# A change to a kernel

A Trainium2 kernel in Tile for eight cores. Each change is traced through the code before it is run; then its result is given, and at the end why.

## The inputs

From the reference program:

~~~python
D_MODEL = 1024
BATCH = 1
SEQ = 1024
DEPTH = 2
CHUNK = 64
N_META = 16
HEAD_DIM = 64
N_GROUPS = 4
GROUP_W = D_MODEL // N_GROUPS
MIX_W = N_GROUPS * GROUP_W
CONV_K = 3
SWA_HEADS = GROUP_W // HEAD_DIM
SWA_KV_HEADS = SWA_HEADS // 2
SWA_GQA = SWA_HEADS // SWA_KV_HEADS
SWA_WINDOW = 128
SWA_WIN_CHUNKS = SWA_WINDOW // CHUNK
ROPE_THETA = 500000.0
ROPE_DIMS = HEAD_DIM // 4
RET_HEADS = GROUP_W // HEAD_DIM
RET_THETA = 10000.0
RET_EPS = 1e-6
RWKV_HEADS = GROUP_W // HEAD_DIM
DECAY_LORA = 32
A_LORA = 32
V_LORA = 32
G_LORA = 64
RWKV_GN_EPS = 64e-5
D_FF = 256 * round(8 * D_MODEL / 3 / 256)
LN_EPS = 1e-5
ALPHA = (2 * DEPTH) ** 0.25
BETA = (8 * DEPTH) ** -0.25
CONV_P = 3 * GROUP_W
SWA_P = SWA_HEADS * HEAD_DIM + 2 * SWA_KV_HEADS * HEAD_DIM
RET_P = 4 * GROUP_W
RWKV_SIZES = (GROUP_W, GROUP_W, GROUP_W, DECAY_LORA, A_LORA, G_LORA)
RWKV_P = sum(RWKV_SIZES)
IN_SIZES = (CONV_P, SWA_P, RET_P, RWKV_P)
IN_P = sum(IN_SIZES)
~~~

The reference program's inputs, by name, type and shape, before any split over the cores:

~~~text
x: bfloat16 [1, 1024, 1024]
meta_tokens: bfloat16 [16, 1024]
ln_in_g: bfloat16 [1024]
ln_in_b: bfloat16 [1024]
w_in: bfloat16 [2, 1024, 3200]
conv_w: bfloat16 [2, 3, 256]
swa_sinks: bfloat16 [2, 4]
rwkv_mu: bfloat16 [2, 896]
rwkv_w0: bfloat16 [2, 256]
rwkv_w_up: bfloat16 [2, 32, 256]
rwkv_a0: bfloat16 [2, 256]
rwkv_a_up: bfloat16 [2, 32, 256]
rwkv_g_up: bfloat16 [2, 64, 256]
rwkv_k_k: bfloat16 [2, 256]
rwkv_k_a: bfloat16 [2, 256]
rwkv_r_k: bfloat16 [2, 4, 64]
rwkv_gn_w: bfloat16 [2, 256]
rwkv_gn_b: bfloat16 [2, 256]
rwkv_v0: bfloat16 [1, 256]
rwkv_v_down: bfloat16 [1, 256, 32]
rwkv_v_up: bfloat16 [1, 32, 256]
w_out: bfloat16 [2, 1024, 1024]
ln1_g: bfloat16 [2, 1024]
ln1_b: bfloat16 [2, 1024]
ffn_w_up: bfloat16 [2, 1024, 5632]
ffn_conv_w: bfloat16 [2, 3, 5632]
ffn_w_down: bfloat16 [2, 2816, 1024]
ln2_g: bfloat16 [2, 1024]
ln2_b: bfloat16 [2, 1024]
~~~

## The kernel

This version passes the check below. Parts that the changes do not touch are left out, as marked.

~~~python
import ml_dtypes
import numpy as np
import concourse.bass as bass
from concourse import mybir
BF = mybir.dt.bfloat16
F32 = mybir.dt.float32
AF = mybir.ActivationFunctionType
OP = mybir.AluOpType
AX = mybir.AxisListType
DBG = None
NT = 144
PF = 16
ALPHA = 4.0 ** 0.25
GROUPS = [list(range(8))]
LEVELS = (4, 8, 16, 32, 64)
NEG = -1e30
RING = 10
DECAY = -float(np.exp(-0.5)) * 0.5
def input_shard_spec():
    return {}
def _gammas():
    return 1.0 - 2.0 ** (-5.0 - np.arange(4, dtype=np.float64))
def _pack(parts):
    off, cols = {}, []
    pos = 0
    for name, a in parts:
        a = np.asarray(a, np.float32).reshape(128, -1)
        off[name] = (pos, a.shape[1])
        pos += a.shape[1]
        cols.append(a)
    return off, np.concatenate(cols, axis=1)
def _const_table():
    i = np.arange(128)[:, None]
    t = np.arange(128)[None, :]
    parts = [("ident", np.eye(128))]
    parts.append(("m2", np.concatenate([(i < t), (i <= t)], axis=1)))
    lv = []
    for s in LEVELS:
        lv.append((t // (2 * s) == i // (2 * s)) & (t // s > i // s))
    parts.append(("lv", np.concatenate(lv, axis=1)))
    parts.append(("n4t", (i // 4 == t // 4) & (i < t)))
    parts.append(("n4n", (i // 4 == t // 4) & (i > t)))
    bo = (i // 64 == t // 64).astype(np.float32)
    parts.append(("bones", bo))
    parts.append(("bmean", bo / 64.0))
    parts.append(("cent", np.eye(128) - bo / 64.0))
    parts.append(("lmean", np.full((128, 128), 1.0 / 1024.0)))
    parts.append(("id2", np.concatenate([np.eye(64), np.eye(64)], axis=0)))
    ra = np.zeros((128, 128))
    rr = np.zeros((128, 128))
    for h in range(2):
        for f in range(8):
            ra[64 * h + f + 8, 64 * h + f] = -1.0
            ra[64 * h + f, 64 * h + f + 8] = 1.0
        for f in range(32):
            rr[64 * h + f + 32, 64 * h + f] = -1.0
            rr[64 * h + f, 64 * h + f + 32] = 1.0
    parts.append(("rota", ra))
    parts.append(("rotr", rr))
    sw = np.zeros((128, 128))
    sw[(np.arange(128) + 64) % 128, np.arange(128)] = 1.0
    parts.append(("swap", sw))
    g = _gammas()
    rm = np.zeros((128, 2, 2, 128))
    for p in range(2):
        for j in range(2):
            rm[:, p, j, :] = np.where(t >= i, g[2 * j + p] ** np.maximum(t - i, 0), 0.0) * 0.125
    parts.append(("retmask", rm))
    kd = np.zeros((128, 2, NT))
    qd = np.zeros((128, 2, NT))
    for p in range(2):
        for j in range(2):
            gg = g[2 * j + p]
            kd[64 * p:64 * p + 64, j, :PF] = gg ** (15 - np.arange(PF)) * 0.125
            kd[64 * p:64 * p + 64, j, PF:] = gg ** (127 - np.arange(128)) * 0.125
            qd[64 * p:64 * p + 64, j, PF:] = gg ** (1 + np.arange(128))
    parts.append(("kdec", kd))
    parts.append(("qdec", qd))
    m2m = np.zeros((128, 2, 32))
    rmm = np.zeros((128, 2, 32))
    for r in range(32):
        for c in range(32):
            if r // 16 == c // 16:
                a, b = r % 16, c % 16
                m2m[r, 0, c] = a < b
                m2m[r, 1, c] = a <= b
                for p in range(2):
                    rmm[r, p, c] = (g[2 * (r // 16) + p] ** (b - a) if b >= a else 0.0) * 0.125
    n4m = np.zeros((128, 2, 32))
    n4m[:32, 1] = (i[:32] // 4 == t[:, :32] // 4) & (i[:32] < t[:, :32])
    n4m[:32, 0] = (i[:32] // 4 == t[:, :32] // 4) & (i[:32] > t[:, :32])
    parts.append(("n4m", n4m))
    m5 = np.zeros((128, 5, 32))
    for q in range(5):
        m5[:, q] = m2m[:, (0, 0, 1, 0, 1)[q]]
    parts.append(("m5", m5))
    parts.append(("retmm", rmm))
    return _pack(parts)
def _core_tables():
    g = _gammas()
    tabs, smalls = [], []
    inv_a = 1.0 / (500000.0 ** (np.arange(0, 16, 2, dtype=np.float64) / 16))
    inv_r = 1.0 / (10000.0 ** (np.arange(0, 64, 2, dtype=np.float64) / 64))
    for c in range(8):
        pos = np.arange(NT) + 128 * c
        ca = np.ones((128, NT))
        sa = np.zeros((128, NT))
        cr = np.zeros((128, NT))
        sr = np.zeros((128, NT))
        for h in range(2):
            for f in range(16):
                ca[64 * h + f] = np.cos(pos * inv_a[f % 8])
                sa[64 * h + f] = np.sin(pos * inv_a[f % 8])
            for f in range(64):
                cr[64 * h + f] = np.cos(pos * inv_r[f % 32])
                sr[64 * h + f] = np.sin(pos * inv_r[f % 32])
        mask = np.full((128, 256), NEG)
        mask[:, :16] = 0.0
        if c > 0:
            mask[:64, 64:128] = 0.0
        mask[:, 128:192] = 0.0
        mask[64:, 192:256] = 0.0
        off, tab = _pack([("mask", mask), ("cosa", ca), ("sina", sa), ("cosr", cr), ("sinr", sr)])
        tabs.append(tab)
        rc = np.zeros((128, 2, 9))
        for p in range(2):
            for j in range(2):
                gg = g[2 * j + p]
                for s in range(8):
                    if s < c:
                        rc[64 * p:64 * p + 64, j, s] = gg ** (128 * (c - 1 - s))
                rc[64 * p:64 * p + 64, j, 8] = gg ** (128 * c)
        bm = np.zeros((128, 2))
        bm[0:16, 0] = 1.0
        bm[16:32, 1] = 1.0
        m0 = np.full((128, 1), 1.0 if c == 0 else 0.0)
        soff, sm = _pack([("m0", m0), ("m1", 1.0 - m0), ("rc", rc), ("bm", bm),
                          ("eps", np.full((128, 1), 1e-5)), ("epsr", np.full((128, 1), 1e-6)),
                          ("epsg", np.full((128, 1), 64e-5)),
                          ("kb", np.full((128, 1), 0.5 * np.log(65536.0) + np.log(0.5)))])
        smalls.append(sm)
    return off, np.stack(tabs), soff, np.stack(smalls)
def kernel(tc, ins, outs):
    nc = tc.nc
    V, S, G, T = nc.vector, nc.scalar, nc.gpsimd, nc.tensor
    out = outs[0]
    coff, ctab = _const_table()
    toff, ttab, soff, stab = _core_tables()
    bf = ml_dtypes.bfloat16
    ctab_d = nc.inline_tensor(ctab.astype(bf), "ctab")
    ttab_d = nc.inline_tensor(ttab.astype(bf), "ttab")
    stab_d = nc.inline_tensor(stab.astype(np.float32), "stab")
    pid_s = nc.sync.partition_id()
    pid_v = nc.vector.partition_id()
    prev_s = (pid_s + 7) % 8
    prev_v = nc.vector.snap((pid_v + 7) % 8)
    def dep(inst, on):
        tc.add_manual_dep(inst.ins, on.ins.name, mybir.DependencyInfo(mybir.DependencyClass.Sync, mybir.DependencyReason.DATA), reason="hold")
    def after(inst, *deps):
        for d in deps:
            if d is not None:
                tc.add_manual_dep(inst.ins, d.ins.name, mybir.DependencyInfo(mybir.DependencyClass.NoSync, mybir.DependencyReason.DATA), reason="table order")
        return inst
    from contextlib import ExitStack
    with ExitStack() as es:
        cp = es.enter_context(tc.sbuf_pool(name="const", bufs=1))
        wp = es.enter_context(tc.sbuf_pool(name="wts", bufs=1))
        ap = es.enter_context(tc.sbuf_pool(name="act", bufs=1))
        pp = es.enter_context(tc.psum_pool(name="pp", bufs=1))
        NB = {"bk": 3, "bs": 2, "acc": 3}
        def bank(dt=F32, tag="bk"):
            if dt == F32:
                return pp.tile([128, 512], F32, name=tag, tag=tag, bufs=NB[tag])
            return pp.tile([128, 1024], BF, name=tag + "b", tag=tag, bufs=NB[tag])
        def abank():
            return bank(F32, "acc")[:, 0:3 * NT].rearrange("p (a t) -> p a t", t=NT)
        ALIAS = {}
        for nm in ("tw", "ta", "ss", "kn", "P_", "PX", "k2", "tv", "vdf", "rwvar", "cz"):
            ALIAS[nm] = ("f32s", 9)
        for nm in ("tg", "rtvar"):
            ALIAS[nm] = ("f32f", 2)
        for nm in ("e1", "e2", "e3", "ksq", "bk", "rkk", "bon", "rwy2", "rwrs", "v0b", "sg", "hid"):
            ALIAS[nm] = ("b16", 8)
        for nm in ("rty2", "rtrs", "rtyb", "rtyq"):
            ALIAS[nm] = ("b16f", 2)
        for nm in ("hb0", "hb1", "hb2", "h1"):
            ALIAS[nm] = ("h", 2)
        ALIAS["lns"] = ("xr2", 1)
        ALIAS["lnq"] = ("xr1", 1)
        ALIAS["ot"] = ("Sc", 1)
        ALIAS["xn"] = ("PT", 1)
        ALIAS["A2"] = ("PT", 1)
        ALIAS["xn2"] = ("sxpe", 1)
        ALIAS["rs3"] = ("rk_", 1)
        for q in range(2):
            ALIAS[f"KT{q}"] = (f"N4{q}", 1)
        ALIAS["Z_"] = ("B40", 1)
        ALIAS["R_"] = ("B41", 1)
        def at(name, shape, dt=BF, bufs=1):
            tag, bufs = ALIAS.get(name, (name, bufs))
            return ap.tile(shape, dt, name=name, tag=tag, bufs=bufs)
        def dump(name, t):
            if DBG is not None:
                DBG(nc, name, t)
        le0 = S.preload_act_table_set("natural_log_exp_and_others")
        xa_ = wp.tile([128, 4096], BF, name="wring", tag="wring", bufs=RING)
        xt = xa_[:, 0:1024]
        nc.sync.dma_start(out=xt, in_=ins["x"][0, bass.ds(pid_s * 128, 128), :])
        xm = xa_[0:32, 1024:2048]
        sm = cp.tile([128, stab.shape[2]], F32, name="sm")
        cbi = cp.tile([128, 128], BF, name="cbi")
        cb = cp.tile([128, ctab.shape[1] - 128], BF, name="cb")
        tb = cp.tile([128, ttab.shape[2]], BF, name="tb")
        lor = cp.tile([128, 2, 6, 128], BF, name="lor")
        vdn = cp.tile([128, 2, 32], BF, name="vdn")
        vup = cp.tile([32, 256], BF, name="vup")
        G.memset(lor[:], 0.0)
        ident = cbi[:]
        S.dma_start(out=cbi[:], in_=ctab_d[:, 0:128])
        nc.sync.dma_start(out=sm[:], in_=stab_d[bass.ds(pid_s, 1), :, :].rearrange("a p f -> p (a f)"))
        nc.sync.dma_start(out=xm[16:32, :], in_=ins["x"][0, bass.ds(prev_s * 128 + 112, 16), :])
        def C(name):
            o, n = coff[name]
            return ident if name == "ident" else cb[:, o - 128:o - 128 + n]
        def SM(name, k=0):
            o, n = soff[name]
            return sm[:, o + k:o + k + 1]
        def TB(name):
            o, n = toff[name]
            return tb[:, o:o + n]
# ... lines 231 to 241 left out
        def load_params(nm_, rows, eng):
# ... lines 243 to 249 left out
            pt = bank(BF, "bs")
            T.transpose(pt[:, 0:n], rt[:], ident[0:n, 0:n])
            pc = cp.tile([128, n], F32, name=f"prm{nm_}")
            V.tensor_copy(pc[:], pt[:, 0:n])
# ... lines 254 to 256 left out
        S.dma_start(out=xm[0:16, :], in_=ins["meta_tokens"][:, :])
        prm["A"] = load_params("A", rowsA, [nc.sync, S])
        def PR(l, nm, k=0, n=1):
            t, base, per = pinfo[nm]
            o = base + per * l + k
            return prm[t][:, o:o + n]
        wdma = []
        def wload(out_, in_):
            d = nc.sync.dma_start(out=out_, in_=in_)
            if len(wdma) >= 2:
                dep(d, wdma[-2])
            wdma.append(d)
        def chunk():
            return wp.tile([128, 4096], BF, name="wring", tag="wring", bufs=RING)
        class Cols:
            def __init__(self, src, lo, n, eng):
                self.parts = []
                for c0 in range(0, n, 512):
                    cw = min(512, n - c0)
                    v = chunk()[:, 0:8 * cw].rearrange("p (k n) -> p k n", k=8)
                    wload(v, src[:, :, lo + c0:lo + c0 + cw])
                    self.parts.append(v)
            def __call__(self, k, m):
                return self.parts[m // 4][:, k, 128 * (m % 4):128 * (m % 4) + 128]
        wts = []
        for l in range(2):
            w = {}
            wi = ins["w_in"][l].rearrange("(k p) n -> p k n", p=128)
            for nm, lo, n in (("r", 2304, 896), ("t", 1280, 1024), ("s", 768, 512), ("c", 0, 768)):
                w[nm] = Cols(wi, lo, n, nc.sync)
                if nm == "r" and l == 0:
                    nc.sync.dma_start(out=cb[:], in_=ctab_d[:, 128:])
                    nc.sync.dma_start(out=tb[:], in_=ttab_d[bass.ds(pid_s, 1), :, :].rearrange("a p f -> p (a f)"))
            w["o"] = Cols(ins["w_out"][l].rearrange("(k p) n -> p k n", p=128), 0, 1024, nc.sync)
            wu = ins["ffn_w_up"][l].rearrange("(k p) (u n) -> p k u n", p=128, u=2)
            wd = ins["ffn_w_down"][l].rearrange("(k p) n -> p k n", p=128)
            w["u"], w["d"] = [], []
            w["if"] = len(wdma)
            for i in range(11):
                u = chunk()[:].rearrange("p (k u n) -> p k u n", k=8, u=2)
                for hf in range(2):
                    wload(u[:, :, hf, :], wu[:, :, hf, 256 * i:256 * i + 256])
                w["u"].append(u)
                if i % 2 == 0:
                    nk = min(4, 22 - 2 * i)
                    dd = chunk()[:, 0:nk * 1024].rearrange("p (k n) -> p k n", k=nk)
                    wload(dd, wd[:, 2 * i:2 * i + nk, :])
                    w["d"].append(dd)
            wts.append(w)
        for l in range(2):
            G.dma_start(out=lor[0:32, l, 0:2, :], in_=ins["rwkv_w_up"][l].rearrange("r (j f) -> r j f", j=2))
            G.dma_start(out=lor[32:64, l, 2:4, :], in_=ins["rwkv_a_up"][l].rearrange("r (j f) -> r j f", j=2))
            G.dma_start(out=lor[64:128, l, 4:6, :], in_=ins["rwkv_g_up"][l].rearrange("r (j f) -> r j f", j=2))
        hb = at("hb0", [128, 8, NT])
        tset = {"le": le0, "th": None}
        sel = cp.tile([32, 16], BF, name="sel")
        V.tensor_scalar(sel[:], ident[0:32, 0:16], SM("m0")[0:32], None, OP.mult)
        V.scalar_tensor_tensor(sel[:], ident[0:32, 16:32], SM("m1")[0:32], sel[:], OP.mult, OP.add)
        last = None
        for src, n, c0 in ((xt, 128, PF), (xm, 32, 0)):
# ... lines 317 to 332 left out
            for k in range(8):
                if n == 128:
                    T.transpose(pt[:, 128 * k:128 * k + n], xn[0:n, 128 * k:128 * k + 128], ident)
                else:
                    T.matmul(ptf[:, 16 * k:16 * k + 16], xn[0:n, 128 * k:128 * k + 128], sel[:], start=True, stop=True)
            for k in range(8):
                if n == 128:
                    o_, i_ = hb[:, k, c0:c0 + n], pt[:, 128 * k:128 * k + n]
                else:
                    o_, i_ = hb[:, k, 0:16], ptf[:, 16 * k:16 * k + 16]
                if k % 2 == 0:
                    V.tensor_scalar(o_, i_, PR(0, "lni_g", k), PR(0, "lni_b", k), OP.mult, OP.add)
                else:
                    S.activation(o_, i_, AF.Identity, bias=PR(0, "lni_b", k), scale=PR(0, "lni_g", k))
        tset["th"] = after(S.preload_act_table_set("exp_and_others"), last)
        dump("hb0", hb)
        drv = []
        for l in range(2):
            d = cp.tile([128, 20], F32, name=f"drv{l}")
# ... lines 352 to 357 left out
        scan1 = cp.tile([128, 2, NT], F32, name="scan1")
# ... lines 359 to 362 left out
        for s in LEVELS:
            for p in range(2):
                Xz[s, p] = cp.tile([128, 2, 128], BF, name=f"Xz{s}{p}")
                G.memset(Xz[s, p][:], 0.0)
        gbd = cp.tile([128, 8, 2, 128], BF, name="gbd")
        G.memset(gbd[:], 0.0)
        sbd = cp.tile([128, 2, 2, 128], BF, name="sbd")
        G.memset(sbd[:], 0.0)
        vB = cp.tile([128, 128], BF, name="vB")
        G.memset(vB[:], 0.0)
        ka = cp.tile([128, 2, 128], BF, name="ka")
        G.memset(ka[:], 0.0)
        xs1 = cp.tile([128, 544], BF, name="xs1")
        G.memset(xs1[:], 0.0)
        u_ = cp.tile([128, 2, NT + 2], F32, name="cu")
# ... lines 378 to 381 left out
        fcw = cp.tile([128, 264], F32, name="fcw")
        pt = bank(BF, "bs")
        for q in range(4):
            T.transpose(pt[:, 66 * q:66 * q + 66], fr[:, q, :], ident[0:66, 0:66])
        V.tensor_copy(fcw[:], pt[:, 0:264])
        G.dma_start(out=vdn[:], in_=ins["rwkv_v_down"][0].rearrange("(j p) r -> p j r", p=128))
        G.dma_start(out=vup[:], in_=ins["rwkv_v_up"][0])
        V.tensor_scalar(drv[1][:, 15:17], PR(0, "v0", 0, 2), 0.5, None, OP.mult)
        snk = cp.tile([128, 8], F32, name="snk")
        snb = at("snb", [128, 8])
        G.dma_start(out=snb[:], in_=ins["swa_sinks"][:, :].flatten().partition_broadcast(128))
        V.tensor_copy(snk[:], snb[:])
        def inproj(w, tiles, hb, tag="bk", cuts=((0, NT),)):
            b = bank(F32, tag)
            bv = b[:, 0:3 * NT].rearrange("p (a t) -> p a t", t=NT)
            for c0, c1 in cuts:
                for a, m in enumerate(tiles):
                    for k in range(8):
                        T.matmul(bv[:, a, c0:c1], w(k, m), hb[:, k, c0:c1], start=(k == 0), stop=(k == 7), skip_group_check=True)
            return bv
        def bc(x, n):
            return x.unsqueeze(1).to_broadcast([x.shape[0], n, x.shape[1]])
        def v2(b):
            return b[:, 0:2 * NT].rearrange("p (a t) -> p a t", t=NT)
        vfirst = cp.tile([128, 2, NT], F32, name="vfirst")
        def halo(h, held, n):
            tl = at("tl", [128, 32], BF, 1)[:, 0:8 * n]
            V.tensor_copy(tl.rearrange("p (k t) -> p k t", t=n), h[:, :, NT - n:NT])
            rv = at("rvh", [128, 256], BF, 1)[:, 0:64 * n].rearrange("p (r f) -> p r f", r=8)
            with tc.collective(replica_groups=GROUPS, shared_outs=[rv], sems=1) as cc:
                (recv,) = cc.sems
                inc = cc.remote_dma_broadcast_einops(rv, tl, remote_sem=recv, repeat="R p t -> S p R t")
                cc.wait_inc(recv, inc, acquire=[rv])
            t1 = at("t1h", [128, 8, 4], BF, 1)[:, :, 0:n]
            got = V.tensor_scalar(t1, rv[:, bass.ds(prev_v, 1), :].rearrange("p a (k t) -> p (a k) t", t=n), SM("m1"), None, OP.mult)
# ... lines 417 to 458 left out
        def prefix(src, name):
            t = at("px_" + name, [128, 2, PF])
            (G if name in ("kr", "bt", "kt") else V).tensor_copy(t[:], src[:, :, 0:PF])
            return t[:].rearrange("p j t -> p (j t)")
        def meta_tok(src, tag):
            b = bank(BF, tag)
            bv = b[0:32, 0:128].rearrange("r (p f) -> r p f", p=2)
            T.transpose(b[0:32, 0:128], src, ident)
            return bv
        def main_tok(srcs, tag):
            b = bank(BF, tag)
            for a, (src, j) in enumerate(srcs):
                T.transpose(b[:, 128 * a:128 * a + 128], src[:, j, PF:NT], ident)
            return b
        HV = [slice(0, 64), slice(64, 128)]
        for l in range(2):
# ... lines 475 to 481 left out
            for tl in ((6, 2, 3), (0, 1), (4, 5)) if l == 0 else ((6, 4, 5), (2, 3), (0, 1)):
                bv = inproj(w["r"], tl, hb, "bk", ((PF, NT), (0, PF)) if l == 0 else ((0, NT),))
                for a, m in enumerate(tl):
                    S.activation(pr[:, m, :], bv[:, a, :], AF.Identity, scale=dv[:, m:m + 1])
# ... lines 486 to 488 left out
            def tanh(*a, **k):
                tanhs.append(after(S.activation(*a, AF.Tanh, **k), tset["th"]))
# ... lines 491 to 536 left out
            P_ = at("P_", [128, 2, NT], F32)
# ... lines 538 to 544 left out
            PX = at("PX", [128, 2, NT], F32)
# ... lines 546 to 573 left out
            for p in range(2):
                b4 = at(f"B4{p}", [128, 2, 2, 128])
                (V if p == 0 else G).tensor_tensor(b4[:].rearrange("q a j t -> q (a j) t"), N4[p][:].rearrange("q a j t -> q (a j) t"), bc(ident, 4), OP.add)
                B4.append(b4)
            a2_ = at("A2", [128, 2, 2, 2, 128])
# ... lines 579 to 600 left out
            MS = {}
# ... lines 602 to 609 left out
            def blk(x, s, e):
                return x.rearrange("q j (b e s) -> q j b e s", e=2, s=s)[:, :, :, e, :]
            for s in LEVELS:
# ... lines 613 to 625 left out
                for p in range(2):
# ... lines 627 to 629 left out
                    for j in range(2):
                        T.matmul(tv_[:, j], Xz[s, p][:, j, :], blk(Tt[p][:], s, 1)[:, j], start=True, stop=False, skip_group_check=True)
                        T.matmul(tv_[:, j], ident, blk(Tt[p][:], s, 1)[:, j], start=False, stop=True, skip_group_check=True)
                    if not last:
                        for j in range(2):
# ... lines 635 to 673 left out
            VT = at("VT", [128, 2, 128])
            KH = at("KH", [128, 2, 128])
            BH = at("BH", [128, 2, 128])
            R_ = at("R_", [128, 2, 2, 128])
# ... lines 678 to 693 left out
            G.tensor_tensor(ar[:, :, 1, 0:PF], rr[:, :, 0:PF], e3[:, :, 0:PF], OP.mult)
            arm = prefix(ar[:, :, 0, :], "ar")
            armv = ar[:, :, :, 0:PF].rearrange("q j a t -> q a j t")
            m5 = C("m5").rearrange("p (a t) -> p a t", a=5)[0:32]
            n4m = C("n4m").rearrange("p (a t) -> p a t", a=2)[0:32]
            M4 = at("M4", [32, 2, 2, 32])
            AM = at("AM", [32, 2, 4, 32])
            for p in range(2):
                sl = HV[p]
                b = bank(F32, "bs")
                bv = b[0:32, 0:160].rearrange("p (a t) -> p a t", a=5)
                T.matmul(bv[:, 0, :], arm[sl, :], btm[sl, :], start=True, stop=True)
                T.matmul(bv[:, 1:3, :], btm[sl, :], armv[sl], start=True, stop=True)
                T.matmul(bv[:, 3:5, :], ktm[sl, :], armv[sl], start=True, stop=True)
                V.tensor_tensor(M4[:, p], bv[:, 0:2, :], n4m, OP.mult)
                V.tensor_tensor(AM[:, p], bv[:, 1:5, :], m5[:, 1:5, :], OP.mult)
            MB = at("MB", [32, 2, 2, 32])
            G.tensor_tensor(MB[:].rearrange("q p a t -> q (p a) t"), M4[:].rearrange("q p a t -> q (p a) t"), bc(ident[0:32, 0:32], 4), OP.add)
            MMs = []
            for si in range(2):
# ... lines 714 to 721 left out
            MA = at("MA", [32, 2, 2, 32])
# ... lines 723 to 728 left out
            MT = at("MT", [32, 2, 2, 32], BF, 2)
            for a in range(2):
                V.tensor_tensor(MT[:, :, a], bv[:, :, a], MB[:, :, 1 - a], OP.add)
            for si in range(2):
# ... lines 733 to 736 left out
                XM = at("XM", [32, 2, 32], BF, 2)
# ... lines 738 to 745 left out
                MT = MT2
            VM = at("VM", [32, 2, 64])
            KM = at("KM", [32, 2, 2, 64])
            BM = at("BM", [32, 2, 2, 64])
# ... lines 750 to 756 left out
            RM = at("RM", [32, 2, 64])
# ... lines 758 to 762 left out
            UM = at("UM", [32, 2, 64])
# ... lines 764 to 782 left out
            def evac(dst, src, **k):
                with tc.high_priority():
                    S.activation(dst, src, AF.Identity, **k)
            bv = inproj(w["s"], [0, 1, 2], hb, "acc")
            evac(qs[:, 0:2], bv[:, 0:2], scale=0.125)
            evac(qs[:, 2], bv[:, 2])
            bv = inproj(w["s"], [3], hb, "acc")
            evac(vs_[:], bv[:, 0, :])
            for tl, dst in (((2, 3), qk[:, 2:4]), ((4, 5), vt_[:]), ((0, 1), qk[:, 0:2])):
                bv = inproj(w["t"], tl, hb, "acc")
                if tl == (0, 1):
                    evac(dst, bv[:, 0:2])
                else:
                    with tc.high_priority():
                        V.tensor_copy(dst, bv[:, 0:2])
            bv = inproj(w["t"], [6, 7], hb, "acc")
            with tc.high_priority():
                V.tensor_scalar(gc[:], bv[:, 0:2, :], -80.0, None, OP.max)
            for tl in ((0, 1, 2), (3, 4, 5)):
                bv = inproj(w["c"], tl, hb, "acc")
                evac(cbx[:, tl[0]:tl[0] + 3], bv)
            Z_ = at("Z_", [128, 2, 2, 128])
# ... lines 805 to 839 left out
            b = bank(BF, "acc")
            T.transpose(b[:, 0:128], vs_[:, PF:NT], ident)
            T.transpose(b[0:16, 128:256], vs_[:, 0:PF], ident)
            vO = at("vO", [128, 128])
            S.activation(vO[:], b[:, 0:128], AF.Identity)
# ... lines 845 to 869 left out
            VR = at("VR", [128, 2, 128])
            KR = at("KR", [128, 2, 128])
# ... lines 872 to 874 left out
            VRM = at("VRM", [32, 2, 64])
            S.activation(VRM[:], meta_tok(prefix(vt_, "vt"), "acc"), AF.Identity)
            KRM = at("KRM", [32, 2, 2, 64])
# ... lines 878 to 891 left out
            S.activation(xs1[:, 0:256], br[:, 0:256], AF.Identity)
            with tc.collective(replica_groups=GROUPS, shared_outs=[xr1[:], xr2[:]], sems=2) as cc:
                r2, r1 = cc.sems
                inc2 = cc.remote_dma_broadcast_einops(xr2[:], xs2[:].rearrange("p a j f -> p (a j f)"), remote_sem=r2, repeat="R p t -> S p R t")
                inc1 = cc.remote_dma_broadcast_einops(xr1[:], xs1[:], remote_sem=r1, repeat="R p t -> S p R t")
                cc.wait_inc(r2, inc2, acquire=[xr2[:]])
                cc.wait_inc(r1, inc1, acquire=[xr1[:]])
            V.tensor_copy(gg[:], v2(lg))
            V.tensor_tensor(ar[:, :, 1, PF:NT], rr[:, :, PF:NT], e3[:, :, PF:NT], OP.mult)
# ... lines 901 to 911 left out
            for j in range(2):
                T.matmul(qv[:, j, :], ident, ar[:, j, 1, PF:NT], start=True, stop=False, skip_group_check=True)
                for p in range(2):
                    T.matmul(qv[HV[p], j, :], Z_[:, p, j, 0:64], AT[p][:, 1, j, :], start=False, stop=True, skip_group_check=True)
            QT = at("QT", [128, 2, 128])
# ... lines 917 to 927 left out
            xv2 = xr2[:].rearrange("p r (a j f) -> p r a j f", a=3, j=2)
            with tc.high_priority():
                for c0, c1 in ((0, 2), (2, 7)):
                    got = V.tensor_copy(gbd[HV[0], c0:c1, :, HV[0]], xv2[HV[0], c0:c1, 0])
# ... lines 932 to 977 left out
                sT.append(s_)
            krp, qrp = prefix(kr_, "kr"), qr_[:, :, 0:PF]
            sTm = at("sTm", [32, 2, 32])
            rmm = C("retmm").rearrange("q (p t) -> q p t", p=2)[0:32]
            for p in range(2):
                sl = HV[p]
                b = bank(F32, "acc")
                T.matmul(b[0:32, 0:32], krp[sl, :], qrp[sl, :], start=True, stop=True)
                after(V.tensor_tensor(sTm[:, p, :], b[0:32, 0:32], rmm[:, p, :], OP.mult), got)
            G.tensor_tensor(u_[:, :, 2:NT + 2], cbx[:, 2:4, :], cbx[:, 4:6, :], OP.mult)
            cv = at("cv", [128, 3, 2, NT])
            for q in range(3):
                for j in range(2):
                    S.activation(cv[:, q, j, :], u_[:, j, q:NT + q], AF.Identity, scale=PR(l, "conv", 2 * q + j))
            G.tensor_tensor(cv[:, 0], cv[:, 0], cv[:, 1], OP.add)
            G.tensor_tensor(cv[:, 0], cv[:, 0], cv[:, 2], OP.add)
            G.tensor_tensor(ym[:, 0:2, :], cbx[:, 0:2, :], cv[:, 0], OP.mult)
            sbk = []
            for p in range(2):
                sl = HV[p]
                b = bank(F32, "bs")
                bv = b[:].rearrange("q (j k) -> q j k", j=2)
                T.matmul(bv, ident, bc(TB("mask"), 2), start=True, stop=False, skip_group_check=True)
                for j in range(2):
                    T.matmul(bv[:, j, 128:256], qs[sl, j, PF:NT], (qs[sl, 2, PF:NT] if p == j else ksw[sl, PF:NT]), start=False, stop=False, skip_group_check=True)
                sbk.append(bv)
            sink = snk[:, 4 * l:4 * l + 4].rearrange("q (j p) -> q p j", j=2)
            def softmax(s, n, name, pe, p):
                mx = at(f"{name}mx{p}", [128, 2], F32)[0:n]
                V.tensor_reduce(mx, s, AX.X, OP.max)
                V.tensor_tensor(mx, mx, sink[0:n, p], OP.max)
                nm = at(f"{name}nm{p}", [128, 2], F32)[0:n]
                V.tensor_scalar(nm, mx, -1.0, None, OP.mult)
                es_ = at(f"{name}es{p}", [128, 2], F32)[0:n]
                V.tensor_tensor(es_, sink[0:n, p], mx, OP.subtract)
                l1 = after(S.activation(es_, es_, AF.Exp), le)
                su = at(f"{name}su{p}", [128, 2], F32)[0:n]
                for j in range(2):
                    l1 = after(S.activation(pe[:, j, :], s[:, j, :], AF.Exp, bias=nm[:, j:j + 1], accum_out=su[:, j:j + 1]), le)
                V.tensor_tensor(su, su, es_, OP.add)
                V.reciprocal(su, su)
                for j in range(2):
                    V.tensor_scalar(pe[:, j, :], pe[:, j, :], su[:, j:j + 1], None, OP.mult)
                return l1
            sk4 = sink[0:16]
            mm = at("smm", [16, 2, 2], F32)
            mmf = mm[:].rearrange("q p j -> q (p j)")
            sd = at("smd", [16, 4, 17], F32)
            sms = []
            for p in range(2):
                sl = HV[p]
                b = bank(F32, "acc")
                for j in range(2):
                    T.matmul(b[0:16, 16 * j:16 * j + 16], qs[sl, j, 0:PF], (qs[sl, 2, 0:PF] if p == j else ksw[sl, 0:PF]), start=True, stop=True)
                sms.append(b[0:16, 0:32].rearrange("q (a k) -> q a k", k=16))
                after(V.tensor_reduce(mm[:, p], sms[p], AX.X, OP.max), got)
            V.tensor_tensor(mm[:], mm[:], sk4, OP.max)
            for p in range(2):
                V.tensor_tensor(sd[:, 2 * p:2 * p + 2, 0:16], sms[p], mm[:, p].unsqueeze(2).to_broadcast([16, 2, 16]), OP.subtract)
            V.tensor_tensor(sd[:, :, 16].rearrange("q (p j) -> q p j", p=2), sk4, mm[:], OP.subtract)
            exs = [after(S.activation(sd[:], sd[:], AF.Exp), le)]
            V.tensor_reduce(mmf, sd[:], AX.X, OP.add)
            V.reciprocal(mmf, mmf)
            pem = at("smpe", [16, 4, 16])
            V.tensor_tensor(pem[:], sd[:, :, 0:16], mmf.unsqueeze(2).to_broadcast([16, 4, 16]), OP.mult)
            b = bank(BF, "acc")
            for a in range(4):
                T.transpose(b[0:16, 16 * a:16 * a + 16], pem[:, a, :], ident[0:16, 0:16])
            PTm = at("PTm", [16, 2, 2, 16])
            V.tensor_copy(PTm[:].rearrange("q p j t -> q (p j t)"), b[0:16, 0:64])
            b = bank(F32, "acc")
            for p in range(2):
                for j in range(2):
                    T.matmul(b[HV[p], 16 * j:16 * j + 16], vMt[:, 64 * j:64 * j + 64], PTm[:, p, j, :], start=True, stop=True)
            S.activation(ym[:, 2:4, 0:PF], b[:, 0:32].rearrange("q (j t) -> q j t", j=2), AF.Identity)
            lo = PF - 2 if l else 0
            accs = [abank() for _ in range(3)]
            def outproj(ks, first=False, final=False):
                for b_ in range(3):
                    for k in ks:
                        for o in range(3 * b_, min(8, 3 * b_ + 3)):
                            mo = T.matmul(accs[b_][:, o % 3, lo:], w["o"](k, o), ym[:, k, lo:], start=(first and k == ks[0] and o % 3 == 0), stop=(final and k == ks[-1]), skip_group_check=True)
            def headnorm(y, eps, name, gate, held=None):
                y2 = at(name + "y2", [128, 2, NT])
                after(S.activation(y2[:], y, AF.Square), held)
                yq = at(name + "yq", [128, 2, NT])
                V.tensor_tensor(yq[:], y, gate[:], OP.mult)
                b2 = bank()
                for j in range(2):
                    T.matmul(v2(b2)[:, j, :], C("bmean"), y2[:, j, :], start=True, stop=True)
                var = at(name + "var", [128, 2, NT], F32)
                after(S.activation(var[:], v2(b2), AF.Ln, bias=eps), le)
                rs = at(name + "rs", [128, 2, NT])
                last = S.activation(rs[:], var[:], AF.Exp, scale=-0.5)
                return yq, rs, last
            with tc.high_priority():
                for j in range(2):
                    T.matmul(yv[:, j, PF:NT], sbd[:, 0, j, :], QT[:, j, :], start=False, stop=(j == 1), skip_group_check=True)
                yq, rs, ex1 = headnorm(yv, SM("epsg"), "rw", gq)
                V.tensor_tensor(yq[:], yq[:], rs[:], OP.mult)
                V.tensor_tensor(ym[:, 6:8, :], yq[:], bon[:], OP.add)
            V.tensor_copy(ka[:, :, 64:128], xr1[:, bass.ds(prev_v, 1), 256:384].rearrange("p a (h t) -> p (a h) t", h=2))
            V.tensor_copy(ka[:, :, 0:16], xr1[:, 0, 384:416].rearrange("p (h t) -> p h t", h=2))
            V.tensor_copy(vB[64:128, :], xr1[64:128, bass.ds(prev_v, 1), 416:544].rearrange("p a t -> p (a t)"))
            V.tensor_copy(vB[0:16, :], xr1[0:16, 0, 416:544])
            pe = at("sxpe", [128, 2, 2, 256])
            for p in range(2):
                sl = HV[p]
                bv = sbk[p]
                for j in range(2):
                    T.matmul(bv[:, j, 0:128], qs[sl, j, PF:NT], ka[sl, 0 if p == j else 1, 0:128], start=False, stop=(j == 1), skip_group_check=True)
                exs.append(softmax(bv, 128, "sx", pe[:, p], p))
            rc = soff["rc"][0]
            rx = xr1[:, :, 0:256].rearrange("p r (a j f) -> p r a j f", a=2, j=2)
            Sr = at("Sr", [128, 2, 8, 64], F32)
            rcv = sm[:, rc:rc + 18].rearrange("q (j s) -> q j s", j=2)
            for j in range(2):
                G.tensor_tensor(Sr[:, j, 0:7], rx[:, 0:7, 0, j, :], rcv[:, j, 0:7].unsqueeze(2).to_broadcast([128, 7, 64]), OP.mult)
            G.tensor_tensor(Sr[:, :, 7], rx[:, 0, 1], rcv[:, :, 8].unsqueeze(2).to_broadcast([128, 2, 64]), OP.mult)
            for n_ in (4, 2, 1):
                G.tensor_tensor(Sr[:, :, 0:n_], Sr[:, :, 0:n_], Sr[:, :, n_:2 * n_], OP.add)
            for p in range(2):
                sl = HV[p]
                G.tensor_copy(sbd[sl, 1, :, sl], Sr[sl, :, 0])
            br_ = bank()
            ov = v2(br_)
            for p in range(2):
                sl = HV[p]
                T.matmul(ov[sl, :, 0:PF], VRM[:, p, :], sTm[:, p, :], start=True, stop=False, skip_group_check=True)
                for j in range(2):
                    T.matmul(ov[sl, j, PF:NT], VR[:, j, sl], sT[p][:, j, :], start=False, stop=False, skip_group_check=True)
            for j in range(2):
                lo_ = after(T.matmul(ov[:, j, PF:NT], sbd[:, 1, j, :], qh2[:, j, PF:NT], start=False, stop=(j == 1), skip_group_check=True), lc)
            yq, rs, ex2 = headnorm(ov, SM("epsr"), "rt", gr, exs[-1])
            V.tensor_tensor(ym[:, 4:6, :], yq[:], rs[:], OP.mult)
            PT = at("PT", [128, 2, 2, 2, 128])
            for hf in range(2):
                b = bank(BF, "bs")
                for p in range(2):
                    for j in range(2):
                        T.transpose(b[:, 256 * p + 128 * j:256 * p + 128 * j + 128], pe[:, p, j, 128 * hf:128 * hf + 128], ident)
                if hf == 0:
                    V.tensor_copy(PT[:, hf].rearrange("q p j t -> q (p j t)"), b[:, 0:512])
                else:
                    S.activation(PT[:, hf].rearrange("q p j t -> q (p j t)"), b[:, 0:512], AF.Identity)
            bo = bank(F32, "bs")
            for p in range(2):
                sl = HV[p]
                for j in range(2):
                    js = slice(64 * j, 64 * j + 64)
                    T.matmul(bo[sl, 128 * j:128 * j + 128], vB[:, js], PT[:, 0, p, j, :], start=True, stop=False, skip_group_check=True)
                    T.matmul(bo[sl, 128 * j:128 * j + 128], vO[:, js], PT[:, 1, p, j, :], start=False, stop=True, skip_group_check=True)
            S.activation(ym[:, 2:4, PF:NT], bo[:, 0:256].rearrange("q (j t) -> q j t", j=2), AF.Identity)
            outproj((0, 1), first=True)
            outproj((6, 7))
            outproj((4, 5))
            outproj((2, 3), final=True)
            dump(f"ym{l}", ym)
            h1 = at("h1", [128, 8, NT], BF, 1)
            lx = layernorm(l, "ln1", accs, hb, h1, le, 17, lo)
            si_set = after(S.preload_act_table_set("silu_and_others"), lx, ex1, ex2, *exs)
            halo(h1, 0 if l else w["if"] + 11, 2 if l else 4)
            dump(f"h1{l}", h1)
            accs = [abank() for _ in range(3)]
            silus, hids = [], []
            ao = PF if l else 0
            LAG = 4
            def down(m):
                for o in range(8):
                    T.matmul(accs[o // 3][:, o % 3, ao:], w["d"][m // 4][:, m % 4, 128 * o:128 * o + 128], hids[m][:, ao:], start=(m == 0 and o % 3 == 0), stop=(m == 21), skip_group_check=True)
            for i in range(11):
                for q in range(2):
                    m = 2 * i + q
                    b = bank(F32, "bs" if m % 5 in (1, 3) else "bk")
                    bv = v2(b)
                    for c0, c1 in (((PF, NT), (lo, PF)) if m < 3 else ((lo, NT),)):
                        for hf in range(2):
                            for k in range(8):
                                T.matmul(bv[:, hf, c0:c1], w["u"][i][:, k, hf, 128 * q:128 * q + 128], h1[:, k, c0:c1], start=(k == 0), stop=(k == 7), skip_group_check=True)
                    cz = at("cz", [128, 2, NT], F32, 3)
                    for hf in range(2):
                        c_ = 132 * l + 22 * hf + m
                        S.activation(cz[:, hf, ao:], bv[:, hf, ao:], AF.Identity, scale=fcw[:, 88 + c_:89 + c_])
                        V.scalar_tensor_tensor(cz[:, hf, max(ao, 1):NT], bv[:, hf, max(ao, 1) - 1:NT - 1], fcw[:, 44 + c_:45 + c_], cz[:, hf, max(ao, 1):NT], OP.mult, OP.add)
                        V.scalar_tensor_tensor(cz[:, hf, max(ao, 2):NT], bv[:, hf, max(ao, 2) - 2:NT - 2], fcw[:, c_:c_ + 1], cz[:, hf, max(ao, 2):NT], OP.mult, OP.add)
                    sg = at("sg", [128, NT], F32, 3)
                    silus.append(after(S.activation(sg[:, ao:], cz[:, 1, ao:], AF.Silu), si_set))
                    hid = at("hid", [128, NT], BF, 4)
                    (G if m < 21 else V).tensor_tensor(hid[:, ao:], sg[:, ao:], cz[:, 0, ao:], OP.mult)
                    hids.append(hid)
                    for d in ([m - LAG] if m < 21 else range(m - LAG, 22)):
                        if d >= 0:
                            down(d)
            hb = at(f"hb{l + 1}", [128, 8, NT])
            le2 = after(S.preload_act_table_set("natural_log_exp_and_others"), *silus)
            lx = layernorm(l, "ln2", accs, h1, hb, le2, 17 if l == 0 else 0, ao)
            if l == 0:
                tset["th"] = after(S.preload_act_table_set("exp_and_others"), lx)
            dump(f"hn{l}", hb)
        ot = at("ot", [128, 1024])
        b = bank(BF)
        for k in range(8):
            T.transpose(b[:, 128 * k:128 * k + 128], hb[:, k, PF:NT], ident)
        V.tensor_copy(ot[:, 0:512], b[:, 0:512])
        S.activation(ot[:, 512:1024], b[:, 512:1024], AF.Identity)
        ov_ = out[0].rearrange("(r p) f -> p r f", p=128)
        for q in range(2):
            og = chunk()[:].rearrange("p (r f) -> p r f", r=8)
            with tc.collective(replica_groups=GROUPS, shared_outs=[og], sems=1) as cc:
                (recv,) = cc.sems
                inc = cc.remote_dma_broadcast_einops(og, ot[:, 512 * q:512 * q + 512], remote_sem=recv, repeat="R p t -> S p R t")
                cc.wait_inc(recv, inc, acquire=[og])
            nc.sync.dma_start(out=ov_[:, :, 512 * q:512 * q + 512], in_=og)
~~~

## The check

Each version is built for the chip and then run in the instruction-level simulator with its race detector on. The run must end, and the outputs must be finite and agree with the reference within bounds. A version can fail by a data race, a semaphore race, a deadlock, NaN or inf, wrong values, a read of memory that it has not written, or a refusal by the build. The simulator fills memory that was never written with NaN and refuses most reads of bytes that still belong to an earlier tile. Tile gives a tile its slot at its first write; tiles of one tag take their slots in the order in which the code first writes them, while other ready work may be reordered; a deadlock over slots is found when the kernel is built.

## Change 1, to the kernel above

~~~diff
--- before.py
+++ after.py
@@ -2,6 +2,7 @@
 import numpy as np
 import concourse.bass as bass
 from concourse import mybir
+from concourse.libnrt import PhysicalAddress, get_dma_mask_from_physical, logical_to_physical_core_id
 BF = mybir.dt.bfloat16
 F32 = mybir.dt.float32
 AF = mybir.ActivationFunctionType
@@ -1175,16 +1176,30 @@
                 tset["th"] = after(S.preload_act_table_set("exp_and_others"), lx)
             dump(f"hn{l}", hb)
         ot = at("ot", [128, 1024])
-        b = bank(BF)
-        for k in range(8):
-            T.transpose(b[:, 128 * k:128 * k + 128], hb[:, k, PF:NT], ident)
-        V.tensor_copy(ot[:, 0:512], b[:, 0:512])
-        S.activation(ot[:, 512:1024], b[:, 512:1024], AF.Identity)
+        for q in range(2):
+            b = bank(BF)
+            for k in range(4):
+                T.transpose(b[:, 128 * k:128 * k + 128], hb[:, 4 * q + k, PF:NT], ident)
+            if q == 0:
+                V.tensor_copy(ot[:, 0:512], b[:, 0:512])
+            else:
+                S.activation(ot[:, 512:1024], b[:, 0:512], AF.Identity)
         ov_ = out[0].rearrange("(r p) f -> p r f", p=128)
-        for q in range(2):
-            og = chunk()[:].rearrange("p (r f) -> p r f", r=8)
-            with tc.collective(replica_groups=GROUPS, shared_outs=[og], sems=1) as cc:
-                (recv,) = cc.sems
-                inc = cc.remote_dma_broadcast_einops(og, ot[:, 512 * q:512 * q + 512], remote_sem=recv, repeat="R p t -> S p R t")
-                cc.wait_inc(recv, inc, acquire=[og])
-            nc.sync.dma_start(out=ov_[:, :, 512 * q:512 * q + 512], in_=og)
+        og = [chunk()[:].rearrange("p (r f) -> p r f", r=8) for _ in range(2)]
+        with tc.collective(replica_groups=GROUPS, shared_outs=og, sems=2) as cc:
+            for arm in tc.SwitchCoreId([mybir.EngineType.Pool]):
+                node, rank = arm.node_id_4, arm.logical % 8
+                phys = [logical_to_physical_core_id(arm.logical - rank + k, node, trn_type="TRN2") for k in range(8)]
+                masks = [get_dma_mask_from_physical(phys[k], phys[0]) for k in range(8)]
+                if rank:
+                    pa = PhysicalAddress.from_phys(phys[0], node_id=node)
+                    for q in range(2):
+                        cc.remote_dma(og[q][:, rank, :], ot[:, 512 * q:512 * q + 512], remote_sem=cc.sems[q], pid=pa.pnc, routing_id=pa.rid, dma_engine_mask=masks[rank])
+                else:
+                    cc.wait_entry_barrier(synchronizes=og)
+                    for q in range(2):
+                        cc.wait_inc(cc.sems[q], sum(bin(m).count("1") for m in masks[1:]), acquire=[og[q]])
+        nc.sync.dma_start(out=out[0, 0:128, :], in_=ot[:])
+        with tc.If(pid_s == 0):
+          for q in range(2):
+            nc.sync.dma_start(out=ov_[:, 1:8, 512 * q:512 * q + 512], in_=og[q][:, 1:8, :])
~~~

### Trace

1. The diff, in order.
   - Import: three names from `concourse.libnrt`, which touch no memory.
   - Final transposes: one bf16 bank holding eight blocks becomes two `bk` banks holding four each. `ot` halves are written by V and S.
   - `og`: both `wring` chunks are taken before one collective with two semaphores.
   - Transfer: the broadcast to all cores becomes `cc.remote_dma` from ranks 1..7 to rank 0, inside a per-core switch on Pool. Rank 0 gets an entry-barrier wait and two counted waits.
   - Stores: `ot` goes to rows 0..127 on every core. Slots 1..7 of `og` go to the rest under `tc.If(pid_s == 0)`.

2. Transposes. At q=0, k=0..3 read `hb[:, 0..3, PF:NT]`, which is 128 tokens each, into bank columns 0, 128, 256 and 384. At q=1, k=0..3 read `hb[:, 4..7]` into the same columns of a second bank. V copies `b[:, 0:512]` to `ot[:, 0:512]`, and S copies `b[:, 0:512]` of the second bank to `ot[:, 512:1024]`. Feature 4 therefore lands at column 512, as before. Each half fills 512 of 1024 bf16 columns, which is 1 KiB of a 2 KiB bank.

3. Do the two evacuations or the PE collide in PSUM? The Trainium skill's PSUM page makes two engines on one bank and quadrant an error, even when both only read. Here V reads one bank while PE writes the other, and S reads the second. Tag `bk` has three slots, so the two tiles live in separate banks, and earlier FFN users of `bk` have their readers recorded. The overlap that the change permits is between different banks. The bf16 transposes have unit step and even runs, so each element lands at its own address.

4. Slots for `og`. One chunk is 4096 bf16, or 8 KiB per partition, and the tag has ten slots. Two more chunks at the tail were also taken before; only the moment of taking moves. Weight readers of the old slots are all before the final `layernorm`, and nothing after them waits on the new chunks in order to finish. No slot cycle appears. `og[q]` viewed as `(r f)` with r=8 gives f=512, matching `ot[:, 512*q:512*q+512]`.

5. Rank arithmetic. In an arm, `rank = arm.logical % 8`, and `arm.logical - rank + k` walks the eight cores of the group. For rank 1 the destination is `og[q][:, 1, :]`, for rank 4 slot 4, for rank 7 slot 7. The store maps slot r to rows 128r..128r+127 by `"(r p) f -> p r f"`. Rank r loaded x rows at `pid_s * 128`, so slots and rows agree. No two senders share bytes.

6. Semaphore count. Each sender passes `dma_engine_mask=masks[rank]`, and rank 0 waits for `sum(bin(m).count("1") for m in masks[1:])` on `cc.sems[q]`. A DMA's completion is counted per participating engine by the Trainium skill's DMA page, with the total normally brought up to 16. Would a remote transfer give popcount or 16? The page does not describe the increment of `remote_dma` under a mask. The code's sum counts exactly the seven senders' mask bits and leaves out the unused `masks[0]`. If the increment is one per mask engine, the wait is exact: 7 senders with n engines give 7n. This stays a builder dependency, not a printed contradiction.

7. Can one semaphore be filled by the wrong transfer? A shared semaphore could let a later transfer fill an earlier one's count. Here q=0 uses `sems[0]` and q=1 uses `sems[1]`, and each wait asks for the full sum of all seven. A partial set cannot reach it, so landing order among the senders is harmless.

8. Can a sender write rank 0's `og` while an old weight tile is still there? The two chunks are named in `shared_outs=og`, and rank 0 has `cc.wait_entry_barrier(synchronizes=og)`. The passing broadcasts likewise carry no printed sender-side wait, so the ready signal belongs to the collective itself. Rank 0 sends nothing, and the explicit barrier line gives it the entry step that its arm would otherwise lack. How the sender's `remote_dma` consumes that signal is not printed, so no missing edge can be proved.

9. Reads of `og`. On rank 0, slot 0 is never written, since no core sends it. The store reads `og[q][:, 1:8, :]` only, and rows 0..127 come from `ot[:]` directly. On ranks 1..7 `og` is wholly unwritten, but the reading DMAs sit under `tc.If(pid_s == 0)`. No NaN read arises on either side. On rank 0, `acquire=[og[q]]` puts Pool's wait before the SP store.

10. `ot` has several readers: the Pool sends and the SP store. All follow the V and S copies as recorded dependencies, and nothing writes `ot` afterwards. The two output stores cover rows 0..127 and 128..1023, so they do not overlap in DRAM.

11. What do the other cores' outputs hold? Rank 3 stores its own rows 384..511 at output rows 0..127 and leaves the rest unwritten. If every core's output were compared, that would be NaN or wrong values. The check says only that the outputs must agree; which core's copy is read is not printed. The unconditional `ot` store is right only for rank 0. The guard on the second store shows that other cores are meant to end without a full result, but this does not settle the comparison.

12. Engines and operands. The sends are issued from Pool and the operands are SBUF, which GpSimd DMAs may touch; PSUM is not involved. The stores are plain SP DMAs of bf16, with the same dtype as before. `pid_s == 0` uses the sync engine's own value, and the guarded body holds only sync instructions, so no other engine needs the value.

13. Is a hang possible? Ranks 1..7 have no counted data wait, and rank 0 waits on them; they need rank 0's readiness, which it gives on entry before waiting. No circular wait is visible.

14. Weighing. No fault is certain on the printed lines. The riskiest new access is rank 0's SP read of `og[q][:, 1:8, :]`, closed by `cc.wait_inc(..., acquire=[og[q]])` with the full sum over seven senders. Open risks are the comparison of the other cores' outputs and the increment under a mask. The forecast is a pass with moderate confidence.

Verdict before the run: it passes the check (chance of passing: 63 in 100).

### Result

The version passed the check.

## Why change 1 passed

A near version read memory that it had not written, or went out of bounds:

~~~text
concourse.bass_interp.WorkerFailure: Worker process crashed during simulation: 6 (exit code 1), 8 (exit code 1)
Worker 6 raised RuntimeError: Attempt to read data for sbuf tensor wring_4686 (id: 547) accessed memory that's potentially conflicting with
- wring_236 (line 271, id: 57)
(The other workers' errors are in this exception's `raised`, and on stderr.)
~~~

From that version to this one:

~~~diff
--- before.py
+++ after.py
@@ -1201,4 +1201,5 @@
                         cc.wait_inc(cc.sems[q], sum(bin(m).count("1") for m in masks[1:]), acquire=[og[q]])
         nc.sync.dma_start(out=out[0, 0:128, :], in_=ot[:])
-        for q in range(2):
+        with tc.If(pid_s == 0):
+          for q in range(2):
             nc.sync.dma_start(out=ov_[:, 1:8, 512 * q:512 * q + 512], in_=og[q][:, 1:8, :])
~~~

The easiest place to break is the read of `og`. Only rank 0's chunks receive anything: ranks 1..7 push into `og[q][:, rank, :]` on core 0, and on their own cores `og` is a `wring` slot that nothing has written since its last weight tile. The line that keeps this right is `with tc.If(pid_s == 0):` around the store of `og[q][:, 1:8, :]`.

The near version differs only by that guard. There every core issued the store, and workers 6 and 8 crashed; worker 6's message names `wring_4686` in conflict with the earlier `wring_236`. Since the guard on this store is all that differs and the guarded version passes, that read is the store's read of `og`, meeting an old tile's bytes. The deciding rule is the check's own: most reads of bytes that still belong to an earlier tile are refused, this store's among them.

On rank 0 the store leaves out slot 0, which no core sends, and rows 0..127 come from `ot`. `cc.wait_inc` runs no wait on Pool; it declares the count, and because of `acquire=[og[q]]` the later SP read of `og[q]` waits for all seven senders. After the join, the dependent waits for the largest total over the arms, which is rank 0's. Each half has its own semaphore. In the passing kernel before the change, the broadcast filled all eight slots on every core, so the unguarded store was sound.

On a chip. No chip run of this version is shown, and a pass in the simulator leaves that open.

The trace in hindsight. Step 9 decided it: slot 0 skipped, `og` wholly unwritten on ranks 1..7, the store under the guard. Step 9 is false in "puts Pool's wait before the SP store": `wait_inc` executes nothing by default, and the SP store itself waits for the count. Step 13 rests on the same idea in "before waiting"; no Pool wait for the senders' data follows the barrier there. Step 8's sender side and step 6's increment under a mask were left open as builder behaviour; the pass settles both for the simulator, and likewise step 11's doubt about the other cores' outputs. The recounted slots, shapes and row ranges hold.

To carry over. When a broadcast to all cores becomes a push to one core, check that every later read of the receive buffer is confined to that core and to the slots that some sender writes.
